# A change to a kernel

A Trainium2 kernel in Tile. Each change is traced through the code before it is run; then its result is given, and at the end why.

## The inputs

From the reference program:

~~~python
D_MODEL = 1024
BATCH = 1
SEQ = 512
DEPTH = 1
CHUNK = 64
Q_BLOCK = 128
MLA_HEADS = 8
MLA_NOPE = 64
MLA_ROPE = 32
MLA_QK = MLA_NOPE + MLA_ROPE
MLA_V = 64
Q_LORA = 256
KV_LORA = 128
ROPE_BASE = 10000.0
CA_HEADS = 8
CA_HEAD_DIM = 64
LEFT_CHUNKS = 8
BAND = (LEFT_CHUNKS + 1) * CHUNK
MAX_REL = 256
MLA_WIDTH = MLA_HEADS * MLA_V
CA_WIDTH = CA_HEADS * CA_HEAD_DIM
IN_WIDTHS = (Q_LORA, KV_LORA, MLA_ROPE, CA_WIDTH, CA_WIDTH, CA_WIDTH, D_MODEL, D_MODEL)
IN_WIDTH = Q_LORA + KV_LORA + MLA_ROPE + 3 * CA_WIDTH + 2 * D_MODEL
N_GROUPS = 4
EXPERTS_PER_GROUP = 8
N_EXPERTS = N_GROUPS * EXPERTS_PER_GROUP
TOP_K = 2
EXPERT_FF = 256
NORM_EPS = 1e-6
NEG_INF = -1e30
N_MOD = 6
DEPTH_2 = 2
N_HEADS = 8
HEAD_DIM = D_MODEL // N_HEADS
IDX_HEADS = 8
IDX_DIM = 64
IDX_TOPK_MAX = 256
N_KV_GROUPS = 2
HEADS_PER_GROUP = N_HEADS // N_KV_GROUPS
CMP_LEN = 32
CMP_STRIDE = 16
CMP_HID = 256
SLC_BLK = 64
N_SLC_MAX = 16
WIN = 512
D_FF = 4 * D_MODEL
REL_BUCKETS = 32
Q_BLK = 128
def setup_inputs(seed=0):
    out = dict(first_inputs(seed))
    for name, value in second_inputs(seed + 1).items():
        if name != "x":
            out[name + "_2"] = value
    return out
def setup_inputs(seed=0):
    import zlib
    import numpy as np
    out = dict(_drawn_inputs(seed))
    spreads = {}
    factors = {'g_mix': 2.709,
     'g_q': 6.94,
     'g_kv': 2.857,
     'b_re': 3.14,
     'g_attn_2': 3.684,
     'g_mlp_2': 5.001,
     'a_g_q_lat_2': 4.937,
     'a_g_kv_lat_2': 8.0,
     'a_g_k_idx_2': 5.03,
     'g_kv_shared_2': 41.803,
     'cmp_pos_k_2': 5.766,
     'g_final_2': 31.525,
     'cmp_pos_v_2': 8.0}
    for name, (base, spread) in spreads.items():
        noise = np.random.default_rng([zlib.crc32(name.encode()), seed]).standard_normal(out[name].shape)
        drawn = base * np.exp(spread * noise) if base else spread * noise
        out[name] = __import__('jax').numpy.asarray(drawn.astype(out[name].dtype))
    for name, factor in factors.items():
        out[name] = (out[name] * factor).astype(out[name].dtype)
    return out
~~~

## The kernel

This version passes the check below. Parts that the changes do not touch are left out, as marked.

~~~python
import contextlib
import math
import numpy as np
import concourse.bass as bass
import concourse.tile as tile
from concourse import mybir
F32 = mybir.dt.float32
F32R = mybir.dt.float32r
I32 = mybir.dt.int32
AF = mybir.ActivationFunctionType
OP = mybir.AluOpType
AX = mybir.AxisListType
T = 512
D = 1024
KD = 8
NEG = -1.0e30
EPS = 1e-6
Y_OVER = 2048
Y_LAST = 1792
Y_ROWS = 2176
# ... lines 21 to 24 left out
class Kern:
# ... lines 26 to 28 left out
        self.A = A
# ... lines 30 to 35 left out
    def mm(self, ps, l, r, start, stop):
        return self.nc.tensor.matmul(ps, lhsT=l, rhs=r, start=start, stop=stop)
# ... lines 38 to 41 left out
    def split(self, src, hi, lo, scale=None, pool=False):
        nc = self.nc
        if scale is None:
            nc.scalar.copy(hi, src)
        else:
            nc.scalar.activation(out=hi, in_=src, func=AF.Copy, scale=scale)
        if pool:
            return nc.gpsimd.tensor_tensor(out=lo, in0=src, in1=fv(hi), op=OP.subtract)
        if scale is None:
            return nc.vector.tensor_tensor(out=lo, in0=src, in1=fv(hi), op=OP.subtract)
        return nc.vector.scalar_tensor_tensor(out=lo, in0=src, scalar=scale, in1=fv(hi), op0=OP.mult, op1=OP.subtract)
# ... lines 53 to 59 left out
        self.split(raw, hi, lo, pool=pool)
# ... lines 61 to 63 left out
    def wraw(self, name, c):
        src = self.A[name][c]
# ... lines 66 to 68 left out
    def bank(self, tag, shape=(128, T)):
        pool = {"mm": self.pmm, "s": self.pss, "t": self.pst, "o": self.pso}[tag]
        return pool.tile(list(shape), F32, tag=tag, name=tag)
# ... lines 72 to 95 left out
        for _ in self.proj_gen(*a, **kw):
# ... lines 97 to 114 left out
        ps = self.bank("o", (128, 4 * len(sqs)))
# ... lines 116 to 119 left out
    def nat_rstd(self, ps, n, exp=False):
# ... lines 121 to 136 left out
    def square(self, acc, src, rows=128, scale=1.0, pool=False):
# ... lines 138 to 151 left out
        st = Ctx()
        st.gain, st.both, st.acc, st.acc2, st.xh, st.xl = gain, both, None, None, [], []
# ... lines 154 to 156 left out
        st, x = self.nx, self.xT[:, k]
# ... lines 158 to 161 left out
        st.acc = self.square(st.acc, x)
# ... lines 163 to 165 left out
        st = self.nx
        st.nat = self.nat_rstd(self.sums([st.acc]), D, exp)
# ... lines 168 to 192 left out
    def transp(self, i, p):
        nc = self.nc
        n = 128 * (i + 1)
        ps = self.pst.tile([128, T], F32, tag="t", name="t")
# ... lines 197 to 199 left out
        pt = self.ph.tile([128, T], F32, tag="pt", name="pt", bufs=4)
        self.copy(pt[:, :n], ps[:, :n])
        return pt
    def copy(self, out, in_):
        self.cpi += 1
        if self.cpi % 3 == 0 and not self.act_copies:
            self.nc.vector.tensor_copy(out, in_)
        else:
            self.nc.scalar.copy(out, in_)
# ... lines 209 to 229 left out
    def run(self):
        tc, nc, A = self.tc, self.nc, self.A
# ... lines 232 to 250 left out
    def pools(self, ctx):
# ... lines 252 to 255 left out
        self.small = pool("small", 4)
# ... lines 257 to 262 left out
        self.ydr = pool("dram", 1, space=bass.MemoryType.DRAM).tile([Y_ROWS, D], F32, name="ydr")
    def phase(self, name):
        return self.tc.tile_pool(name=name, bufs=1)
    def X(self, name, dt=F32):
        return self.ar.tile([128, T], dt, tag="x", name=name, bufs=40)
    def XS(self, name, n, dt=F32):
        return [self.X(f"{name}{i}", dt) for i in range(n)]
    def O(self, name, dt=F32):
# ... lines 271 to 273 left out
    def P(self, tag, bufs, dt=F32):
        return self.ph.tile([128, T], dt, tag=tag, name=tag, bufs=bufs)
    def setup(self):
        nc, A, c = self.nc, self.A, self.const
        self.ident = c.tile([128, 128], F32, name="ident")
# ... lines 279 to 290 left out
    def trig(self):
        nc, A = self.nc, self.A
# ... lines 293 to 312 left out
    def warm(self, n):
        ps = self.bank("o", (128, 128))
        for _ in range(n):
            last = self.mm(ps, self.ones, self.ones, True, True)
# ... lines 317 to 337 left out
    def start(self):
        nc, A = self.nc, self.A
# ... lines 340 to 352 left out
        with self.phase("start") as self.ph:
# ... lines 354 to 380 left out
            for k in range(KD):
# ... lines 382 to 388 left out
                ins = nc.gpsimd.tensor_scalar(hf, xs[k], A1[:, k:k + 1], mod[:, k:k + 1], op0=OP.mult, op1=OP.add)
# ... lines 390 to 398 left out
    def pair_steps(self, prep, evac, at=1, lag=1):
# ... lines 400 to 424 left out
    def block1_mixer(self):
        nc, A = self.nc, self.A
# ... lines 427 to 432 left out
        with self.phase("mla") as self.ph:
# ... lines 434 to 452 left out
            self.split(kt[64:96], krh[64:96], krl[64:96])
# ... lines 454 to 457 left out
            def values(c):
                hi, lo = self.wload("w_vb", c)
                for t in range(4):
                    s = slice(128 * t, 128 * t + 128)
                    for kk in range(2):
                        k = 2 * c + kk
                        self.mm3(pv[t], hh[k][:, s], hl[k][:, s], hi[:, kk], lo[:, kk], k == 0, k == KD - 1)
            values(0)
            ps = self.sums([sqk, sqq])
            nat = self.small.tile([128, 8], F32, tag="nat8", name="nat8")
            v = self.small.tile([128, 8], F32, tag="v8", name="v8")
# ... lines 469 to 474 left out
            self.split(self.wraw("w_ukv", 0), wk, wkl)
            wk, wkl = wk[:, 0], wkl[:, 0]
            nc.vector.scalar_tensor_tensor(out=lat, in0=lat, scalar=gkv, in1=rk, op0=OP.mult, op1=OP.mult)
            self.split(lat, lath[2], latl[2])
            values(2)
            scale = 96.0 ** -0.5
            mq = self.X("mq")
            nc.vector.tensor_scalar(mq[0:64], rq[0:64], scale, None, op0=OP.mult)
            nc.vector.scalar_tensor_tensor(out=mq[R], in0=tr[R], scalar=scale, in1=rq[R], op0=OP.mult, op1=OP.mult)
            values(3)
            for t in range(4):
                nc.scalar.copy(vb[t], pv[t])
            va = self.XS("va", 4)
            for t in range(4):
# ... lines 489 to 491 left out
                nc.scalar.copy(va[t], ps)
# ... lines 493 to 495 left out
            kbuf = [(self.X("kh", F32R), self.X("kl", F32R)) for _ in range(3)]
            kbuf.append((self.P("kh", 1, F32R), self.P("kl", 1, F32R)))
            for pair in kbuf:
                for dst, src in zip(pair, (krh, krl)):
                    nc.gpsimd.tensor_scalar(dst[64:96], fv(src[64:96]), 1.0, 1.0, op0=OP.mult, op1=OP.mult)
            wq, wql = [self.ph.tile([128, 2, 512], F32R, name=f"wq{j}") for j in range(2)]
            def prep(hp):
                if hp % 2 == 0:
                    self.split(self.wraw("w_uq", hp // 2), wq, wql)
# ... lines 505 to 508 left out
                for e in range(2):
                    h = 2 * hp + e
                    kh, kl = kbuf[h % 4]
                    self.split(pk[64 * e:64 * e + 64], kh[0:64], kl[0:64])
# ... lines 513 to 519 left out
                    qh, ql = self.O("qh", F32R), self.O("ql", F32R)
                    self.split(qf[0:96], qh[0:96], ql[0:96], pool=False)
# ... lines 522 to 525 left out
            def ev_in(b, ps):
                if b < 6:
                    ev_qk(b + 2, ps)
                else:
                    g = self.X("gate")
                    nc.scalar.activation(out=g, in_=ps, func=AF.Tanh, scale=0.5)
# ... lines 532 to 535 left out
            self.pair_steps(prep, lambda hp, o: nc.scalar.copy(oa[hp], o), 3)
            for _ in ada:
                pass
        ob = [self.O(f"ob{i}") for i in range(4)]
        oh, ol = [None] * 8, [None] * 8
        def split_o(i, o):
            oh[i], ol[i] = self.X("oh", F32R), self.X("ol", F32R)
            self.split(o, oh[i], ol[i])
        self.np = 6
        with self.phase("band") as self.ph:
            def prep(hp):
                qh, ql, kh, kl = [self.X("qkb", F32R) for _ in range(4)]
                self.split(qkb[:, hp], qh, ql)
                self.split(qkb[:, 4 + hp], kh, kl)
                qs, ks, vs, ms = [], [], [], []
                for e in range(2):
                    h = 2 * hp + e
                    m = self.P("ms", 4)
                    nc.sync.dma_start(m, A["rel_bias"][h])
# ... lines 555 to 563 left out
            self.pair_steps(prep, lambda hp, o: nc.scalar.copy(ob[hp], o))
            for g in self.fillers:
                for _ in g:
                    pass
        self.fillers = []
        with self.phase("mixout") as self.ph:
            self.preload("w_in", 14)
            for i, o in enumerate(oa + ob):
                split_o(i, o)
            xT = self.xT = self.R("xT")
            nc.sync.dma_start(xT, A["x"].rearrange("k p t -> p k t"))
            mh, ml = [], []
            gb = []
            def ev_gate(b, ps):
                g = self.P("gb", 2)
                nc.scalar.activation(out=g, in_=ps, func=AF.Tanh, scale=0.5)
                gb.append(g)
            for m in range(8):
# ... lines 582 to 594 left out
                mh.append(self.O("mh", F32R))
                ml.append(self.P("ml", 8, F32R))
                self.split(part[0], mh[m], ml[m], 0.5)
# ... lines 598 to 612 left out
            self.early = {}
            self.proj_tr("w_out", range(8), mh, ml, ev_out)
            logits(7)
    def first_onehot(self, is_, iota, shape, name):
        nc = self.nc
        n = shape[-1]
        v = self.ph.tile(shape, F32, tag="fo", name="fo", bufs=2)
        nc.vector.scalar_tensor_tensor(out=v, in0=is_, scalar=-64.0, in1=iota, op0=OP.mult, op1=OP.add)
        m = self.ph.tile(shape[:2], F32, tag="fm", name="fm", bufs=2)
        nc.vector.tensor_reduce(out=m, in_=v, axis=AX.X, op=OP.min)
        oh = self.ph.tile(shape, F32, tag=name, name=name, bufs=1)
        nc.vector.tensor_tensor(out=oh, in0=v, in1=m.unsqueeze(2).broadcast_to(shape), op=OP.is_equal)
        return oh
    def moe_prelude(self):
# ... lines 627 to 631 left out
        wr, ws = [self.X(n)[:, 0:288].rearrange("p (k e) -> p k e", e=36) for n in ("wrout", "wshift")]
        nc.sync.dma_start(wr, self.A["w_route"])
        br = self.vec("b_route")
        self.mul(ws, wr, mod[:, 24:32].unsqueeze(2).broadcast_to((128, KD, 36)))
        self.mul(wr, wr, a2.unsqueeze(2).broadcast_to((128, KD, 36)))
        pb = self.bank("o", (128, 36))
        for k in range(KD):
            self.mm(pb, self.ones, ws[:, k], k == 0, k == KD - 1)
# ... lines 640 to 645 left out
        for half in range(2):
            for k in range(4):
                j = 4 * half + k
                nc.gpsimd.tensor_scalar(self.dgA[half][:, 128 * k:128 * k + 128], self.ident, a2[:, j:j + 1], 1.0, op0=OP.mult, op1=OP.mult)
    def clear(self, a, b):
        for r in range(2 * a, 2 * b):
            for half in range(2):
                self.nc.sync.dma_start(self.ydr[128 * r:128 * r + 128, 512 * half:512 * half + 512], self.zero)
    def early_expert(self, e, part):
        nc = self.nc
        if part == 0:
            gu = []
            for k in range(KD):
                gu.append(self.X("we"))
                nc.sync.dma_start(gu[k], self.A["w_gu"][e, k // 2][:, k % 2])
            self.early[e] = [gu, None]
            return
        dn = [[self.O("we") for _ in range(2)] for _ in range(2)]
        for f in range(2):
            for half in range(2):
                nc.sync.dma_start(dn[f][half], self.A["w_dn"][e, f][:, 512 * half:512 * half + 512])
        self.early[e][1] = lambda f, half: dn[f][half]
    def tokens_natural(self):
        nc, tc = self.nc, self.tc
        out = self.h2n = [[[None, None] for _ in range(4)] for _ in range(2)]
        parts = [(half, t) for half in range(2) for t in range(4)]
        rn = self.nx.nat
        ps, full = [], []
        def products(n):
            half, t = parts[n]
            pt = self.bank(("mm", "mm", "s", "t", "s", "t", "s", "t")[n])
            for k in range(4):
                b = slice(128 * k, 128 * k + 128)
                self.last = self.mm(pt[:, b], self.xT[:, 4 * half + k, 128 * t:128 * t + 128], self.dgA[half][:, b], True, True)
            ps.append(pt)
        def upper(n):
            half, t = parts[n]
            out[0][t][half], out[1][t][half] = hi, _ = self.X("h2h", F32R), self.X("h2l", F32R)
            nc.scalar.activation(out=hi, in_=ps[n], func=AF.Copy, scale=rn[:, t:t + 1])
            if n in (2, 3):
                full.append(self.X("h2"))
                nc.scalar.activation(out=full[-1], in_=ps[n], func=AF.Copy, scale=rn[:, t:t + 1])
# ... lines 688 to 691 left out
        def early(n):
            with tc.issue_after(self.subs[n].ins):
                self.lower(ps[n], rn[:, n:n + 1], out[0][n][0], out[1][n][0])
        upper(0)
        early(0)
        for n in range(2, 6):
            products(n)
        with tc.issue_after(self.exps[0].ins):
# ... lines 700 to 703 left out
        with tc.issue_after(self.last.ins):
            self.warmed = self.warm(12)
        yield
        early(1)
        with tc.issue_after(self.exps[1].ins):
# ... lines 709 to 711 left out
        with tc.issue_after(self.behind.ins):
# ... lines 713 to 721 left out
    def route(self, rn, pl):
        nc, ph, st = self.nc, self.ph, self.rt
        io = self.vec("k_iota")
        tri = ph.tile([128, 128], F32, name="tri")
        nc.sync.dma_start(tri, self.A["k_tri"])
# ... lines 727 to 735 left out
        def soft(src, n, name):
            m = t4(name + "m")
            nc.vector.tensor_reduce(out=m, in_=src, axis=AX.X, op=OP.max)
            e = tl(name + "e", n)
            self.subs.append(nc.vector.tensor_tensor(out=e, in0=src, in1=bc(m, n), op=OP.subtract))
            self.exps.append(nc.scalar.activation(out=e, in_=e, func=AF.Exp))
            return e
        def total(e, name):
            z = t4(name)
            nc.vector.tensor_reduce(out=z, in_=e, axis=AX.X, op=OP.add)
            return z
        def best(e, n, name):
            mx = t4(name + "x")
            nc.vector.tensor_reduce(out=mx, in_=e, axis=AX.X, op=OP.max)
# ... lines 750 to 757 left out
        es = tl("es", 8)
        for t in range(4):
            nc.vector.tensor_tensor(out=prod[:, t], in0=el[:, t], in1=goh[:, t].unsqueeze(2).broadcast_to((128, 4, 8)), op=OP.mult)
            nc.vector.tensor_reduce(out=es[:, t], in_=prod[:, t].rearrange("p g e -> p e g"), axis=AX.X, op=OP.add)
        ee = soft(es, 8, "e")
# ... lines 763 to 768 left out
        for j, oh in enumerate((o1, o2)):
# ... lines 770 to 779 left out
        ps = self.bank("o", (128, 5, 32))
        with self.tc.issue_after(self.warmed.ins):
# ... lines 782 to 794 left out
        wts = ph.tile([128, 4, 2], F32, name="wts")
        nc.vector.tensor_tensor(out=wts[:, :, 0], in0=m1, in1=den, op=OP.mult)
        nc.vector.tensor_tensor(out=wts[:, :, 1], in0=m2, in1=den, op=OP.mult)
        cw = tl("cw", 32)
        tmp = tl("tmp32", 32)
        nc.vector.tensor_tensor(out=cw, in0=R[0], in1=bc(wts[:, :, 0], 32), op=OP.mult)
        nc.vector.tensor_tensor(out=tmp, in0=R[1], in1=bc(wts[:, :, 1], 32), op=OP.mult)
        nc.vector.tensor_tensor(out=cw, in0=cw, in1=tmp, op=OP.add)
        yield
        st.pos, st.cw = tl("pos1", 32), cw
# ... lines 805 to 816 left out
        for j, s in enumerate((1, 2, 4, 8, 16)):
# ... lines 818 to 825 left out
        nc.vector.tensor_reduce(out=ebs[:, 0:16], in_=eb, axis=AX.X, op=OP.add)
# ... lines 827 to 830 left out
        nc.vector.tensor_reduce(out=ebs[:, 16:17], in_=npair, axis=AX.X, op=OP.add)
        ids = ph.tile([1, 17], I32, name="ids")
        nc.vector.tensor_copy(ids, ebs)
        yield
        so = ph.tile([128, 32], F32, name="so")
        nc.vector.tensor_tensor(out=so, in0=cur, in1=nb, op=OP.subtract)
        nc.vector.tensor_scalar(so, so, 64.0, -64.0, op0=OP.mult, op1=OP.add)
        slot = tl("slot", 32)
        nc.vector.tensor_tensor(out=slot, in0=pos, in1=so.unsqueeze(1).broadcast_to((128, 4, 32)), op=OP.add)
# ... lines 840 to 842 left out
        oslot = ph.tile([128, 4, 2], F32, name="oslot")
        for j in range(2):
            nc.vector.tensor_tensor(out=tmp, in0=slot, in1=R[j], op=OP.mult)
            nc.vector.tensor_reduce(out=oslot[:, :, j], in_=tmp, axis=AX.X, op=OP.add)
        nc.vector.tensor_scalar(oslot, oslot, -1.0, None, op0=OP.add)
        st.oslot, st.wts, st.ids = oslot, wts, ids
        lane = ph.tile([128, 2], F32, name="lane")
        wr = ph.tile([128, 16, 3], F32, name="wrf")
        nc.vector.tensor_tensor(out=tmp.rearrange("p t n -> p (t n)"), in0=self.ident, in1=self.io, op=OP.mult)
        nc.vector.tensor_reduce(out=lane[:, 0:1], in_=tmp.rearrange("p t n -> p (t n)"), axis=AX.X, op=OP.add)
        nc.vector.tensor_scalar(lane[:, 1:2], lane[:, 0:1], 2.0, None, op0=OP.mult)
        nc.vector.tensor_scalar(wr[:, :, 0], self.io[:, 0:16], 256.0, lane[:, 1:2], op0=OP.mult, op1=OP.add)
        nc.vector.tensor_scalar(lane[64:128, 0:1], lane[64:128, 0:1], -64.0, None, op0=OP.add)
        for e in range(2):
            p = slice(64 * e, 64 * e + 64)
            nc.vector.tensor_scalar(wr[p, :, 1], cnt.rearrange("p (q e) -> p q e", e=2)[p, :, e], lane[p, 0:1], 8192.0, op0=OP.is_le, op1=OP.mult)
        nc.vector.tensor_tensor(out=wr[:, :, 0], in0=wr[:, :, 0], in1=wr[:, :, 1], op=OP.add)
        nc.vector.tensor_scalar(wr[:, :, 1], wr[:, :, 0], 1.0, None, op0=OP.add)
        st.wrow = ph.tile([128, 16, 2], I32, name="wrow")
        nc.vector.tensor_copy(st.wrow, wr[:, :, 0:2])
        row = tl("row", 32)
        nc.vector.scalar_tensor_tensor(out=row, in0=self.io[:, 0:32].unsqueeze(1).broadcast_to((128, 4, 32)), scalar=64.0, in1=pos, op0=OP.mult, op1=OP.add)
        yrow, over, hit = [ph.tile([128, 4, 2], F32, name=n) for n in ("yrow", "over", "hit")]
        for j in range(2):
            nc.vector.tensor_tensor(out=tmp, in0=row, in1=R[j], op=OP.mult)
            nc.vector.tensor_reduce(out=yrow[:, :, j], in_=tmp, axis=AX.X, op=OP.add)
        nc.vector.tensor_scalar(hit, oslot, 128.0, None, op0=OP.is_lt)
        nc.vector.scalar_tensor_tensor(out=over, in0=oslot, scalar=float(Y_OVER - Y_LAST), in1=hit, op0=OP.add, op1=OP.mult)
        nc.vector.tensor_scalar(over, over, float(Y_LAST), None, op0=OP.add)
        nc.vector.tensor_tensor(out=over, in0=over, in1=yrow, op=OP.subtract)
# ... lines 873 to 880 stand in the diff
        gu, dn = [], []
        for c in range(4):
            w = self.ph.tile([128, 2, 512], F32, tag="wm", name="wm", bufs=12)
            nc.sync.dma_start(w, self.A["w_gu"][s, c].rearrange("a p k n -> p (a k) n"))
            gu += [w[:, 0], w[:, 1]]
        for f in range(2):
            w = self.ph.tile([128, 2, 512], F32, tag="wm", name="wm", bufs=12)
            nc.sync.dma_start(w.rearrange("p h n -> p (h n)"), self.A["w_dn"][s, f].rearrange("a p n -> p (a n)"))
            dn.append(w)
        return gu, lambda f, half: dn[f][:, half]
    def up(self, st, q, load):
        nc, ph = self.nc, self.ph
        ws = [load(e) for e in st.es[q]]
        ps = self.bank("s")
        c0 = 128 * q
        for k in range(KD):
            for e in range(2):
                self.mm(ps[64 * e:64 * e + 64], st.xg[k][:, c0 + 64 * e:c0 + 64 * e + 64], ws[e][0][k], k == 0, k == KD - 1)
        hid = ph.tile([128, 256], F32, tag="hid", name="hid", bufs=2)
        nc.scalar.activation(out=hid, in_=ps[:, 0:256], func=AF.Silu)
        nc.vector.tensor_tensor(out=hid, in0=hid, in1=ps[:, 256:512], op=OP.mult)
        return ws, hid
    def down(self, st, q, ws, hid):
        nc, ph = self.nc, self.ph
        pt = self.bank("o", (128, 2, 128))
        for f in range(2):
            nc.tensor.transpose(pt[:, f], hid[:, 128 * f:128 * f + 128], self.ident)
        ht = ph.tile([128, 2, 128], F32, tag="ht", name="ht", bufs=2)
        nc.scalar.copy(ht, pt)
        yh, yl = [], []
        for half in range(2):
            py = self.bank("t")
            for f in range(2):
                for e in range(2):
                    self.mm(py[64 * e:64 * e + 64], ht[:, f, 64 * e:64 * e + 64], ws[e][1](f, half), f == 0, f == 1)
            if st.row is not None:
                y = self.X("y")
                nc.scalar.copy(y, py)
                r = st.row + 128 * q
                if st.row < Y_LAST:
                    nc.gpsimd.indirect_dma_start(out=self.ydr.rearrange("n (f d) -> (n f) d", f=2), in_=y, in_offset=None,
                                                 out_offset=bass.IndirectOffsetOnAxis(ap=self.rt.wrow[:, r // 128, half:half + 1], axis=0),
                                                 bounds_check=2 * Y_ROWS - 1, oob_is_err=False)
                else:
                    nc.scalar.dma_start(self.ydr[r:r + 128, 512 * half:512 * half + 512], y)
                continue
            h, l = [(self.O, self.X)[half](n, F32R) for n in ("yh", "yl")]
            self.split(py, h, l, st.ws[q])
            yh.append(h)
            yl.append(l)
        if yh:
            st.ys.append((yh, yl))
    def gather(self, st, parts, late=False):
        n = st.n
        for js in zip(parts[0::2], parts[1::2]) if late else ((j,) for j in parts):
            pss = [self.bank("mm", (128, 2, 256)) for _ in js]
            for e in range(2):
                for part in range(2):
                    for j, ps in zip(js, pss):
                        k = 2 * j + e
                        for t in range(4):
                            src = self.h2n[part][t][k // 4][:, 128 * (k % 4):128 * (k % 4) + 128]
                            self.mm(ps[:, e, :n], src, st.d[:, t, :n], t == 0 and part == 0, t == 3 and part == 1)
            for j, ps in zip(js, pss):
                g = self.X("xg").rearrange("p (e n) -> p e n", e=2)
                for e in range(2):
                    c = 24 + 2 * j + e
                    self.nc.scalar.activation(out=g[:, e, :n], in_=ps[:, e, :n], func=AF.Identity, bias=self.mod[:, c:c + 1])
                st.xg += [g[:, 0], g[:, 1]]
    def untranspose(self, st):
        nc = self.nc
        for q in range(len(st.es)):
            pt = self.bank("t")
            for t in range(4):
                nc.tensor.transpose(pt[:, 128 * t:128 * t + 128], st.dc[:, t, 128 * q:128 * q + 128], self.ident)
            dt = self.X("dt", F32R)
            nc.vector.tensor_scalar(dt, pt, 0.0, None, op0=OP.not_equal)
            w = self.small.tile([128, 1], F32, tag="cws", name="cws", bufs=4)
            junk = self.X("junk")
            nc.scalar.activation(out=junk, in_=pt, func=AF.Copy, accum_out=w)
            st.dts.append(dt)
            st.ws.append(w)
    def scatter(self, st, ks, done=None):
        nc = self.nc
        n = len(st.ys)
        for k in ks:
            ps = self.bank("mm")
            for i in range(n):
                for part in range(2):
                    self.mm(ps, st.ys[i][part][k // 4][:, 128 * (k % 4):128 * (k % 4) + 128], st.dts[i], i == 0 and part == 0, i == n - 1 and part == 1)
            nc.vector.scalar_tensor_tensor(out=self.xT[:, k], in0=ps, scalar=self.mod[:, 40 + k:41 + k], in1=self.xT[:, k], op0=OP.mult, op1=OP.add)
            if done:
                done(k)
    def unit(self, es, n, row):
        st = Ctx()
        st.es, st.n, st.row, st.xg, st.ys, st.dts, st.ws = es, n, row, [], [], [], []
        if n == 256:
            st.d = self.ph.tile([128, 4, n], F32R, tag="d", name="d", bufs=1)
            if row is None:
                st.dc = self.ph.tile([128, 4, n], F32, tag="dc", name="dc", bufs=1)
        else:
            st.d = self.O("d", F32R).rearrange("p (t n) -> p t n", t=4)
            if row is None:
                st.dc = self.O("dc").rearrange("p (t n) -> p t n", t=4)
        return st
    def base_unit(self, u, cuts=1):
        nc, r = self.nc, self.rt
        st = self.unit([[4 * u, 4 * u + 1], [4 * u + 2, 4 * u + 3]], 256, 256 * u if u < 7 else None)
        s4 = lambda ap: ap.rearrange("p t (e s) -> p t e s", e=4)
        f = (128, 4, 4, 64)
        fc = (128, 4 // cuts, 4, 64)
        io = self.io[:, 1:65].unsqueeze(1).unsqueeze(1).broadcast_to(fc)
        x = slice(4 * u, 4 * u + 4)
        for c in range(cuts):
            t = slice(4 // cuts * c, 4 // cuts * (c + 1))
            self.behind = nc.vector.tensor_tensor(out=s4(st.d)[:, t], in0=io, in1=r.pos[:, t, x].unsqueeze(3).broadcast_to(fc), op=OP.is_equal)
        if st.row is None:
            nc.vector.tensor_tensor(out=s4(st.dc), in0=s4(fv(st.d)), in1=r.cw[:, :, x].unsqueeze(3).broadcast_to(f), op=OP.mult)
        return st
    def over_unit(self, oslot, ids, row=None):
        nc, ph, wts = self.nc, self.ph, self.rt.wts
        es = [nc.values_load(ids[0:1, j:j + 1], engines=[mybir.EngineType.SP], min_val=0, max_val=31) for j in range(2)]
        st = self.unit([es], 128, row)
        for t in range(4):
            a = st.d[:, t, 0:128]
            if row is None:
                b = st.dc[:, t, 0:128]
                c = ph.tile([128, 128], F32, tag="oc", name="oc", bufs=2)
                for j, x in enumerate((b, c)):
                    nc.vector.tensor_scalar(x, self.io, oslot[:, t, j:j + 1], wts[:, t, j:j + 1], op0=OP.is_equal, op1=OP.mult)
                nc.vector.tensor_tensor(out=b, in0=b, in1=c, op=OP.add)
            c = ph.tile([128, 128], F32, tag="oc", name="oc", bufs=2)
# ... lines 1013 to 1039 stand in the diff
        nc.sync.dma_start(io, A["k_iota2"])
        r = self.rt = Ctx()
        self.norm_nat(exp=True)
        self.early_expert(2, 1)
        self.subs, self.exps = [], []
        nat = self.tokens_natural()
        next(nat)
        route = self.route(self.nx.nat, self.pl)
        next(route)
        next(nat)
        next(route)
        next(nat)
        while not hasattr(r, "pos"):
            next(route)
        st = self.base_unit(0, 4)
        next(nat)
        self.gather(st, range(4), True)
# ... lines 1057 to 1081 stand in the diff
        nc.vector.tensor_copy(os2, r.oslot)
        nc.vector.tensor_copy(ids2, r.ids[:, 0:16])
        with self.tc.For_i(0, n, 1):
            nc.vector.tensor_scalar(os2, os2, -128.0, None, op0=OP.add)
# ... lines 1086 to 1097 stand in the diff
        m = self.O("ms")
        self.nc.sync.dma_start(m, self.A["rel_bias_2"][h])
        self.nc.gpsimd.affine_select(out=m, in_=m, pattern=[[-1, T]], compare_op=OP.is_ge, fill=NEG, base=384, channel_multiplier=1)
        return m
    def pv(self, o, i, v, pt, start, stop):
        for j in range(i + 1):
            self.mm(o[:, 128 * i:128 * i + 128], v[j], pt[:, 128 * j:128 * j + 128], start and j == 0, stop and j == i)
    def norm_dsa(self):
        gf = self.vec("g_final")
        ga = self.vec("g_attn0")
        self.mul(ga, ga, gf)
        st = self.norm(ga, gf)
        self.gf = gf
        st.first = []
        for name, b in (("a_w_idx", 0), ("a_w_in", 0)):
            src = self.A[name][b]
            n = src.shape[2]
            raw = self.ph.tile(list(src.shape), F32, tag="wm", name="wm", bufs=12)
            self.nc.sync.dma_start(raw, src)
            w = []
            for half in range(2):
                w.append([self.X("wf", F32R)[:, 0:4 * n].rearrange("p (k n) -> p k n", k=4) for _ in range(2)])
                self.split(raw[:, 4 * half:4 * half + 4], *w[half], pool=True)
            st.first.append((self.bank("s"), n, w))
# ... lines 1122 to 1125 left out
    def dsa_first(self, k):
        st = self.nx
        for ps, n, w in st.first:
            hi, lo = w[k // 4]
            self.mm3(ps[:n], hi[:, k % 4], lo[:, k % 4], st.xh[k], st.xl[k], k == 0, k == KD - 1)
    def dsa(self):
        nc, A, xT, small = self.nc, self.A, self.xT, self.small
        st = self.nx
# ... lines 1134 to 1139 left out
        def s4(name, n=4):
            return small.tile([128, n], F32, tag=name, name=name, bufs=1)
        def ev_idx(b, ps):
            self.split(ps[0:64], kih[0:64], kil[0:64], gk[0:64])
            nc.scalar.copy(w8[0:8], ps[64:72])
            sq["k"] = self.square(None, ps[0:64], 64)
            nc.scalar.copy(kih[64:128], fv(kih[0:64]))
            nc.scalar.copy(kil[64:128], fv(kil[0:64]))
        def ev(b, ps):
            if b < 2:
                nc.scalar.activation(out=cq[b], in_=ps, func=AF.Copy, scale=gq[:, b:b + 1])
                self.split(cq[b], cqh[b], cql[b])
                sq["q"] = self.square(sq.get("q"), ps)
            else:
                nc.scalar.copy(kf, ps)
# ... lines 1155 to 1165 left out
        def factors(*parts):
            w = 4 * len(parts)
            v, f = s4("fv" + str(w), w), s4("f" + str(w), w)
            for j, (src, n) in enumerate(parts):
                nc.vector.scalar_tensor_tensor(out=v[:, 4 * j:4 * j + 4], in0=src, scalar=1.0 / n, in1=rr2, op0=OP.mult, op1=OP.mult)
# ... lines 1171 to 1175 left out
        self.dsa_first(KD - 1)
# ... lines 1177 to 1181 left out
        pt = self.bank("o", (128, 4, 8))
        for t in range(4):
            nc.tensor.transpose(pt[:, t], w8[0:8, 128 * t:128 * t + 128], self.ident[0:8, 0:8])
        nc.vector.tensor_copy(wi, pt)
# ... lines 1186 to 1188 left out
        for _ in range(3):
# ... lines 1190 to 1192 left out
        for b in range(4):
# ... lines 1194 to 1197 left out
            self.split(ps, qih[b], qil[b])
            if b == 1:
                for _ in proj:
                    pass
        ps = self.sums([sq["q"], sq["v"]])
# ... lines 1203 to 1208 left out
        def index_step(i, hp):
            n = 128 * (i + 1)
            q = slice(128 * i, 128 * i + 128)
            def a():
                ss = [self.bank("mm" if i == 1 else ("s", "t")[hp % 2]) for _ in range(2)]
                for x, k, first, last in ((qih, kih, True, False), (qih, kil, False, False), (qil, kih, False, True)):
                    for e in range(2):
                        r = slice(64 * e, 64 * e + 64)
                        self.mm(ss[e][:, :n], x[hp][r, q], k[r, :n], first, last)
# ... lines 1218 to 1236 left out
        def topk(i):
# ... lines 1238 to 1241 left out
            else:
                with self.tc.issue_after(last[i + 1].ins):
                    self.mul(sc[:, :n], sc[:, :n], rki[:, :n])
            for r in range(16):
                m8 = small.tile([128, 8], F32, tag="m8", name="m8")
# ... lines 1247 to 1251 left out
            last[i] = nc.vector.tensor_scalar(sb[:, :n], sc[:, :n], -2.0e38, NEG, op0=OP.is_gt, op1=OP.mult)
            yield
        def rounds(i, n=16):
            if i not in best:
                best[i] = topk(i)
            for _ in range(n):
                next(best[i], None)
        best, last = {}, {}
# ... lines 1260 to 1266 left out
        self.split(kf, kvh, kvl, pool=True)
        for b in range(2):
            nc.vector.scalar_tensor_tensor(out=cq[b], in0=cq[b], scalar=128.0 ** -0.5, in1=rq, op0=OP.mult, op1=OP.mult)
            cqh[b], cql[b] = self.X("cqh", F32R), self.X("cql", F32R)
            self.split(cq[b], cqh[b], cql[b])
# ... lines 1272 to 1274 left out
        def query_step(h):
            def a():
# ... lines 1277 to 1284 left out
                if h < 3:
                    self.split(pq, qh, ql)
                else:
                    f = self.P("qf", 2)
                    nc.scalar.copy(f, pq)
                    self.split(f, qh, ql, pool=True)
# ... lines 1291 to 1297 left out
            def c(pa):
                af = self.P("qf", 2)
                nc.scalar.copy(af, pa)
                qa[h] = self.X("qah", F32R), self.X("qal", F32R)
                self.split(af, *qa[h], pool=True)
            return a, b, c
        self.pipe([query_step(h) for h in range(8)], 1)
        pt = self.bank("t")
        for t in range(4):
            nc.tensor.transpose(pt[:, 128 * t:128 * t + 128], kf[:, 128 * t:128 * t + 128], self.ident)
        cn = self.X("cn")
        nc.scalar.copy(cn, pt)
# ... lines 1310 to 1313 left out
        def step(i, h, after):
# ... lines 1315 to 1326 left out
            def c(pt):
# ... lines 1328 to 1330 left out
                for j in range(i + 1):
                    self.mm(o, cnat[j], pt[:, 128 * j:128 * j + 128], j == 0, j == i)
                if h % 4 == 3:
                    x = ot[i, h // 4] = self.X("oth", F32R), self.X("otl", F32R)
                    f = self.P("qf", 2)
                    nc.scalar.copy(f, os[i])
                    self.split(f, *x, pool=True)
# ... lines 1338 to 1344 left out
        for h in range(8):
# ... lines 1346 to 1353 left out
            self.split(po, oh[h], ol[h])
        self.norm(self.vec("g_mlp0"))
        with self.tc.issue_after(last[1].ins):
            rb1 = self.bcast_rows(r1)
            for k in range(KD):
# ... lines 1359 to 1363 left out
    def mlp(self, l):
        nc, xT = self.nc, self.xT
        st = self.nx
# ... lines 1367 to 1369 left out
        else:
            xn = [[None] * 2 for _ in range(4)]
        def hook1():
            st.nat = self.nat_rstd(self.sums([st.acc]), D)
            if l == 1:
                st.rn2 = self.small.tile([128, 4], F32, tag="rn2", name="rn2")
                self.mul(st.rn2, st.nat, st.nat)
        def hook2():
# ... lines 1378 to 1382 left out
            for t in range(4):
                for half in range(2):
                    pt = self.bank("t")
                    for k in range(4):
                        nc.tensor.transpose(pt[:, 128 * k:128 * k + 128], xT[:, 4 * half + k, 128 * t:128 * t + 128], self.ident)
                    a = self.O("xn")
                    nc.scalar.copy(a, pt)
                    xn[t][half] = a
        if l == 1:
            gf = self.ph.tile([128, D], F32, name="gf")
            g = self.A["g_final_2"]
            nc.sync.dma_start(gf, bass.AP(tensor=g.tensor, offset=g.offset, ap=[[0, 128], [1, D]]))
            ss = self.small.tile([128, 8], F32, tag="ssf", name="ssf")
        def finish(t0, t1):
            n = t1 - t0
            s4 = self.small.tile([128, n], F32, tag="s4", name="s4")
            v = ss[:, 2 * t0:2 * t1].rearrange("p (t h) -> p t h", h=2)
            nc.vector.tensor_tensor(out=s4, in0=v[:, :, 0], in1=v[:, :, 1], op=OP.add)
            y = self.small.tile([128, n], F32, tag="y4", name="y4")
            self.col_rstd(s4, y, D)
            for t in range(t0, t1):
                a, b = xn[t]
                nc.scalar.activation(out=a, in_=a, func=AF.Copy, scale=y[:, t - t0:t - t0 + 1])
# ... lines 1406 to 1408 left out
        for q in range(4):
            hh, hl = [], []
            def ev_up(b, ps):
# ... lines 1412 to 1415 left out
                self.split(r, a, c)
                hh.append(a)
                hl.append(c)
            up = self.proj_gen(f"w_up{l}", range(8 * q, 8 * q + 8), xh, xl, ev_up)
            for n, _ in enumerate(up):
# ... lines 1421 to 1433 left out
            else:
                for half in range(2):
                    last = q == 3 and half == 1
                    ps = [self.bank(g) for g in "sstt"]
                    for cc in ((0,), (1,), (2, 3)) if last else ((0,), (1,), (2,), (3,)):
# ... lines 1439 to 1458 left out
    def shared_kv(self):
        nc, A, ph = self.nc, self.A, self.ph
        st = self.nx
        xh, xl = st.xh, st.xl
        raw, kh, kl = {}, {}, {}
        def ev(b, ps):
# ... lines 1465 to 1467 left out
            else:
# ... lines 1469 to 1471 left out
                self.split(f, kh[b], kl[b], pool=True)
        pos = ph.tile([128, 2, 32], F32, name="pos")
        nc.sync.dma_start(pos, A["cmp_pos"])
        self.proj_tr("w_kv", [0, 1, 2, 3], xh, xl, ev, banks=("mm", "s"), hooks=((0, self.norm_nat), (1, self.norm_rb)))
        ss = []
        for j in range(2):
            s = ph.tile([128, 32, 2, 32], F32, tag="st", name="st", bufs=2)
# ... lines 1479 to 1499 left out
        def values(j):
            w = [self.wload("w_kvv", 2 * j + c) for c in range(2)]
            for t in range(4):
                ps = self.bank("mm")
                s = slice(128 * t, 128 * t + 128)
                for k in range(KD):
                    hi, lo = w[k // 4]
                    self.mm3(ps[:, :256], xh[k][:, s], xl[k][:, s], hi[:, k % 4], lo[:, k % 4], k == 0, k == KD - 1)
                nc.scalar.activation(out=vs[t][:, 256 * j:256 * j + 256], in_=ps[:, :256], func=AF.Copy, scale=st.nat[:, t:t + 1])
        values(0)
        pt = self.bank("t", (128, 2, 128))
        for f in range(2):
            nc.tensor.transpose(pt[:, f], hc[:, 128 * f:128 * f + 128], self.ident)
        ht = ph.tile([128, 2, 128], F32, name="hct")
        nc.scalar.copy(ht, pt)
        w2 = [self.wraw("cmp_w2", j) for j in range(2)]
        values(1)
        kc = self.rbp.tile([128, 64], F32, tag="kc", name="kc", bufs=1)
        pk = self.bank("o", (128, 64))
        for f in range(2):
            self.mm(pk, w2[0][:, f], ht[:, f, 0:64], f == 0, f == 1)
# ... lines 1521 to 1533 left out
    def nsa(self, rb, kc, vc, kh, kl, vs):
        nc, A, xT, ph = self.nc, self.A, self.xT, self.ph
# ... lines 1536 to 1558 left out
        pt = self.bank("o", (128, 4, 24))
# ... lines 1560 to 1645 left out
    half = 16
# ... lines 1647 to 1742 left out
~~~

## The check

Each version is built for the chip and then run in the instruction-level simulator with its race detector on. The run must end, and the outputs must be finite and agree with the reference within bounds. A version can fail by a data race, a semaphore race, a deadlock, NaN or inf, wrong values, a read of memory that it has not written, or a refusal by the build. The simulator fills memory that was never written with NaN and refuses most reads of bytes that still belong to an earlier tile. Tile gives a tile its slot at its first write; tiles of one tag take their slots in the order in which the code first writes them, while other ready work may be reordered; a deadlock over slots is found when the kernel is built.

## Change 1, to the kernel above

~~~diff
--- before.py
+++ after.py
@@ -873,8 +873,9 @@
         nc.vector.tensor_scalar(hit, oslot, 0.0, None, op0=OP.is_ge)
         nc.vector.tensor_tensor(out=over, in0=over, in1=hit, op=OP.mult)
         nc.vector.tensor_tensor(out=yrow, in0=yrow, in1=over, op=OP.add)
-        st.yrow = ph.tile([128, 4, 2], I32, name="yrowi")
-        nc.vector.tensor_copy(st.yrow, yrow)
+        st.yrow = [ph.tile([128, 4, 2], I32, name=f"yrowi{h}") for h in range(2)]
+        for h in range(2):
+            nc.vector.tensor_scalar(st.yrow[h], yrow, 2.0, float(h), op0=OP.mult, op1=OP.add)
     def load_expert(self, e):
         nc = self.nc
         s = bass.ds(e, 1) if not isinstance(e, int) else slice(e, e + 1)
@@ -1013,27 +1014,35 @@
             nc.vector.tensor_scalar(c, self.io, oslot[:, t, 0:1], None, op0=OP.is_equal)
             nc.vector.scalar_tensor_tensor(out=a, in0=self.io, scalar=oslot[:, t, 1:2], in1=c, op0=OP.is_equal, op1=OP.add)
         return st
-    def combine(self):
+    def combine(self, behind):
         nc, r = self.nc, self.rt
+        ydr = self.ydr.rearrange("n (f d) -> (n f) d", f=2)
+        mark = self.small.tile([128, 1], F32, tag="mark", name="mark", bufs=1)
+        last = nc.gpsimd.tensor_copy(mark, behind)
         zs = []
-        for t in range(4):
-            y = []
-            for j in range(2):
-                w = self.ph.tile([128, 2, 512], F32, tag="wm", name="yg", bufs=12).rearrange("p h n -> p (h n)")
-                nc.gpsimd.indirect_dma_start(out=w, out_offset=None, in_=self.ydr[:, :],
-                                             in_offset=bass.IndirectOffsetOnAxis(ap=r.yrow[:, t, j:j + 1], axis=0))
-                y.append(w)
-            nc.scalar.activation(out=y[0], in_=y[0], func=AF.Copy, scale=r.wts[:, t, 0:1])
-            nc.vector.scalar_tensor_tensor(out=y[1], in0=y[1], scalar=r.wts[:, t, 1:2], in1=y[0], op0=OP.mult, op1=OP.add)
-            zs.append(y[1])
+        for h in range(2):
+            z = []
+            for t in range(4):
+                y = []
+                for j in range(2):
+                    y.append(self.X("yg"))
+                    with self.tc.issue_after(last.ins):
+                        nc.gpsimd.indirect_dma_start(out=y[j], out_offset=None, in_=ydr,
+                                                     in_offset=bass.IndirectOffsetOnAxis(ap=r.yrow[h][:, t, j:j + 1], axis=0))
+                nc.scalar.activation(out=y[0], in_=y[0], func=AF.Copy, scale=r.wts[:, t, 0:1])
+                nc.vector.scalar_tensor_tensor(out=y[1], in0=y[1], scalar=r.wts[:, t, 1:2], in1=y[0], op0=OP.mult, op1=OP.add)
+                z.append(y[1])
+            zs.append(z)
         return zs
-    def add_combined(self, zs):
+    def add_combined(self, zs, done=None):
         nc = self.nc
         for k in range(KD):
             pt = self.bank("mm")
             for t in range(4):
-                nc.tensor.transpose(pt[:, 128 * t:128 * t + 128], zs[t][:, 128 * k:128 * k + 128], self.ident)
+                nc.tensor.transpose(pt[:, 128 * t:128 * t + 128], zs[k // 4][t][:, 128 * (k % 4):128 * (k % 4) + 128], self.ident)
             nc.vector.scalar_tensor_tensor(out=self.xT[:, k], in0=pt, scalar=self.mod[:, 40 + k:41 + k], in1=self.xT[:, k], op0=OP.mult, op1=OP.add)
+            if done:
+                done(k)
     def moe(self, done=None):
         nc, A, ph, xT = self.nc, self.A, self.ph, self.xT
         io = self.io = ph.tile([128, 128], F32, name="io128")
@@ -1057,25 +1066,23 @@
         for _ in route:
             pass
         units = [0, None] + list(range(1, 8))
-        for j, u in enumerate(units):
+        load = lambda e: self.early.pop(e) if isinstance(e, int) and e in self.early else self.load_expert(e)
+        for j, u in enumerate(units[1:] + [7]):
             m = len(st.es)
             if st.row is None:
                 self.untranspose(st)
-            nxt = None
-            if j + 1 < len(units):
-                u = units[j + 1]
-                nxt = self.over_unit(r.oslot, r.ids, Y_OVER) if u is None else self.base_unit(u)
+                break
+            nxt = self.over_unit(r.oslot, r.ids, Y_OVER) if u is None else self.base_unit(u)
             for q in range(m):
-                x = self.up(st, q, lambda e: self.early.pop(e) if isinstance(e, int) and e in self.early else self.load_expert(e))
-                if nxt is not None:
-                    self.gather(nxt, range(4 // m * q, 4 // m * (q + 1)))
+                x = self.up(st, q, load)
+                self.gather(nxt, range(4 // m * q, 4 // m * (q + 1)))
                 self.down(st, q, *x)
-                if nxt is None and q == 0:
-                    zs = self.combine()
-            prev, st = st, nxt
-            if done and j == len(units) - 2:
-                self.norm_dsa()
-        self.add_combined(zs)
+            st = nxt
+        if done:
+            self.norm_dsa()
+        self.down(st, 0, *self.up(st, 0, load))
+        ws = [self.load_expert(e) for e in st.es[1]]
+        behind = ws[1][0][0][:, 0:1]
         n = nc.values_load(r.ids[0:1, 16:17], min_val=0, max_val=7)
         os2 = ph.tile([128, 4, 2], F32, name="os2")
         ids2 = ph.tile([1, 16], I32, name="ids2")
@@ -1086,12 +1093,15 @@
             t = ph.tile([1, 16], I32, name="idst")
             nc.vector.tensor_copy(t[:, 0:14], ids2[:, 2:16])
             nc.vector.tensor_copy(ids2[:, 0:14], t[:, 0:14])
-            st = self.over_unit(os2, ids2)
-            self.gather(st, range(4))
-            self.untranspose(st)
-            self.down(st, 0, *self.up(st, 0, self.load_expert))
-            self.scatter(st, range(KD))
-        self.scatter(prev, range(KD), done)
+            so = self.over_unit(os2, ids2)
+            self.gather(so, range(4))
+            self.untranspose(so)
+            self.down(so, 0, *self.up(so, 0, self.load_expert))
+            self.scatter(so, range(KD))
+        self.down(st, 1, *self.up(st, 1, lambda e: ws.pop(0)))
+        zs = self.combine(behind)
+        self.scatter(st, range(KD))
+        self.add_combined(zs, done)
     def mul(self, out, a, b):
         self.nc.vector.tensor_tensor(out=out, in0=a, in1=b, op=OP.mult)
     def bias_master(self, h):
~~~

### Trace

1. The diff by hunk.
 - Hunk 1 (`route`): the int tile `st.yrow` becomes two tiles `yrowi0` and `yrowi1` holding `2*yrow + h`.
 - Hunk 2 (`combine`, `add_combined`): a `mark` tile and a GpSimd copy are added. Gathers become half rows into tag "x" tiles instead of "wm" tiles. `zs` becomes `zs[h][t]`, and a `done` callback is added.
 - Hunk 3 (`moe`): the unit loop breaks at unit 7. `norm_dsa` and quarter 0 of unit 7 follow. The experts of quarter 1 are then loaded into `ws` (tag "wm"), ahead of the `For_i`.
 - Hunk 4: the loop body uses `so`. After the loop come `down`/`up` of quarter 1, `combine`, `scatter` and `add_combined`.

2. Hunk 1, values. `tensor_scalar(st.yrow[h], yrow, 2.0, float(h), mult, add)` reads `yrow` in fp32 and writes int32. `Y_ROWS` is 2176, so the largest index is 2*2175+1 = 4351, far below the 2^24 up to which the Trainium skill (VectorE page) calls the fp32 computation exact. The view `"n (f d) -> (n f) d", f=2` has 4352 rows of 512. Row 2n+h is columns 512h to 512h+511 of token row n, the same view that `down` scatters into. This closes in favour of the code.

3. Hunk 2, shapes. `self.X("yg")` is [128, 512] F32, the width of one view row. `zs[k // 4][t][:, 128 * (k % 4):...]` with k = 0, 4, 7 gives half 0 columns 0, half 1 columns 0, half 1 columns 384, matching the old `zs[t][:, 128*k]`. The `mark` copy is GpSimd SBUF to SBUF, both F32 [128, 1]. Its source `behind` is `gu[0]` of the second expert, column 0, written by the first `dma_start` of that load. It is legal and written before the read.

4. Hunk 3, loop trips. `units[1:] + [7]` is None, 1, 2, ..., 7, 7, nine trips.
 - Trip 0 has `st` = unit 0 and builds the overflow unit.
 - Trip 4 has `st` = unit 3 and builds unit 4.
 - Trip 7 has `st` = unit 6 and builds unit 7.
 - Trip 8 has `st` = unit 7 with `st.row` None (u < 7 is false), so it runs `untranspose` and breaks.

 No unit is skipped or done twice, and the last 7 is never built. In trip 0, `m` is 2 and the gather ranges are (0,1) and (2,3); for the overflow unit `m` is 1 and the range is 0 to 3. This closes.

5. Unit 7, quarter 0. `es` is [[28, 29], [30, 31]]. `self.up(st, 0, load)` loads experts 28 and 29. `load_expert` makes four tiles for `w_gu` (`for c in range(4)`) and two for `w_dn` (`for f in range(2)`), all `tag="wm", ... bufs=12`. That is 6 per expert and 12 per pair. `up` and `down(st, 0, ...)` are the last readers of these, so all 12 are free once `down`'s matmuls end.

6. The preload. `ws = [self.load_expert(e) for e in st.es[1]]` calls `load_expert(30)` and `load_expert(31)`. Twelve more "wm" tiles are first written here, by DMAs placed before the loop. With `bufs=12` they take every slot of the tag.
 The two `raw` tiles of `norm_dsa`, also "wm", come earlier in code order and are read by their splits, so they free themselves.

7. Who reads `ws` last? The gate/up tiles are read by `self.up(st, 1, lambda e: ws.pop(0))` and the down tiles by `ws[e][1](f, half)` inside `self.down(st, 1, ...)`. Both are written after `with self.tc.For_i(0, n, 1):`. `behind`, one of those tiles, is also read by `nc.gpsimd.tensor_copy(mark, behind)` in `combine`, again after the loop. So none of the 12 slots is released before the loop ends.

8. Does the loop body need "wm" slots? It has `self.down(so, 0, *self.up(so, 0, self.load_expert))`. `up` runs `ws = [load(e) for e in st.es[q]]` over `so.es[0]`, two runtime expert ids. `load_expert` takes the `bass.ds(e, 1)` branch and allocates from the same `self.ph`, tag "wm", bufs 12. That asks for 12 tiles in the body, and the first `dma_start` into `w` needs one slot.
 Free slots at that point: 12 - 12 = 0.

9. Can scheduling escape this? The readers that would free the slots (`up(st, 1)`, `down(st, 1)`) stand after the loop, and they write tiles of tags that the body's `up` and `down` write too (the banks "s", "o" and "t", and `hid`); tiles of one tag are first written in code order, so these readers cannot run before the body. Could the body's tiles take their slots before `ws`? The `ws` DMAs come first in code, and tiles of one tag are first written in that order. The body therefore waits for a slot released only after the loop, and the loop cannot end while its body waits.
 A trip count `n` of 0 at run time does not help, since the body is scheduled and given slots when the kernel is built.

10. Comparison with the earlier form. There, the units' `up`/`down` all ended before the loop. The only "wm" tiles after the last load were the 8 `yg` tiles of `combine`: those were read by `add_combined`, which also stood before the loop. So nothing held "wm" slots across the loop and the body could take 12. The move of `up(st, 1)` below the loop, with its loads left above, is what creates the cycle.

11. Remaining places.
 - `st.xg` of unit 7 holds 4 tag "x" tiles across the loop and `h2n` holds 16 of 40. `norm_dsa` adds 8 `wf`, and two `dt` are held: 30 from printed lines. The body's own `xg` is 4 more, plus `dt`, `junk` and `yl`. The rest of the norm's tiles stand in left-out lines, so the exact total cannot be formed.
 - `cws` has bufs 4: unit 7 holds one across the loop and the body needs one, which fits.
 - `st.dc` of the 256 unit is read by `untranspose` before the loop; the body's `O("d")` and `O("dc")` are other tags.
 - The gathers of `ydr` come after the scatters in code and touch the same DRAM tile, so Tile orders them.
 - `scatter(st, range(KD))` followed by `add_combined(zs, done)` updates every `xT[:, k]` once each, and `done(k)` follows the final add.

12. Weighing. The index arithmetic, unit order and gathers hold up. The "wm" tag has 12 slots; `ws` holds 12 across `For_i`, and the body asks for 12 more that can only come from readers behind the loop. This is certain on every schedule and met while the kernel is built, before any value is computed. The forecast is a deadlock over slots.

Verdict before the run: it deadlocks (chance of passing: 4 in 100).

### Result

The version deadlocked.

~~~text
DeadlockException: Deadlock detected!
Tile wm_6430 (needed by I-6274, BassTileLoopBlock from kernel.py::1091) is waiting for a slot of tag 'wm' (without tag= or offset=, a tile's tag is its name) of pool 'moe' (bufs=12); all of that tag's slots are held by wm_6232, wm_6234, wm_6236, wm_6238, wm_6240, wm_6242, wm_6244, wm_6246, wm_6248, wm_6250, wm_6252, wm_6254.
If the tiles on a line above must be live at the same time, raise bufs= for their tag or give some of them another tag.
  line 1749, in kernel: with tile.TileContext(nc) as tc:
~~~

## Trying a fix

Steps 6 to 9 found this. The twelve named holders, wm_6232 to wm_6254, are the `ws` tiles; wm_6430 belongs to the body's `load_expert`. Their readers, including the `mark` copy of `behind`, must precede `For_i`; moving only `up`/`down` would leave `behind` holding one slot.

~~~diff
--- before.py
+++ after.py
@@ -1083,5 +1083,6 @@
         self.down(st, 0, *self.up(st, 0, load))
         ws = [self.load_expert(e) for e in st.es[1]]
-        behind = ws[1][0][0][:, 0:1]
+        self.down(st, 1, *self.up(st, 1, lambda e: ws.pop(0)))
+        behind = fv(st.ys[1][1][1][:, 0:1])
         n = nc.values_load(r.ids[0:1, 16:17], min_val=0, max_val=7)
         os2 = ph.tile([128, 4, 2], F32, name="os2")
@@ -1099,5 +1100,4 @@
             self.down(so, 0, *self.up(so, 0, self.load_expert))
             self.scatter(so, range(KD))
-        self.down(st, 1, *self.up(st, 1, lambda e: ws.pop(0)))
         zs = self.combine(behind)
         self.scatter(st, range(KD))
~~~

All twelve `ws` tiles now have their last reader before `For_i`, so the body can take twelve. `behind` is quarter 1's `yl`, a tag "x" tile that `scatter` needs after the loop anyway. Printed "x" holders across the loop are 16 `h2n`, 8 `wf`, 2 `dt` and 4 `yh`/`yl`: 30, with a body peak of 6. That equals the passing version. Left-out norm lines and the gathers' ordering after the loop remain the risks, and they look small. Chance of passing: 82 in 100.

The patched version passed the check.

The run confirms that no slot deadlock is left; the patched version was not run on a chip. The patch cures the fault for the check. "must precede `For_i`" is too strong: the `ws` loads could instead stand below the loop. The reader of `behind` alone is also no proven deadlock: the `mark` copy needs nothing from the loop, and ready work may be reordered. That form was not run. Given up are quarter 1's work behind the loop and gathers gated by the last expert's load, since `behind` now comes from quarter 1's `yl`. The two edits were not run apart.

## Why change 1 failed

The deciding rule is the language's: tiles of one tag share its `bufs` slots, and a slot is released after its tile's last accessor. The message shows the holders, but not that release rule. Before the change, both quarters of unit 7 ran `up` and `down` ahead of the loop and `combine` and `add_combined` also stood there, so no `wm` tile was held across it.

On a chip. The build stops while the instructions are being ordered, so no program exists and nothing reaches a chip.

The trace in hindsight. The trace's forecast was right, by the real cause: steps 6 to 9 hold.

Step 10 is false: "The only "wm" tiles after the last load were the 8 `yg` tiles". The old `combine` ran at `q == 0`, before quarter 1 loaded its 12. "those were read by `add_combined`" holds for the four `y[1]` tiles; the four `y[0]` end in `combine`.

Step 11 is false: "30 from printed lines". Quarter 0's `down` also leaves two `X` tiles (half 1 of `yh`, `yl`) until `scatter`, so 4 + 16 + 8 + 2 + 2 = 32. Its list for the body, "plus `dt`, `junk` and `yl`", likewise leaves out the body's half-1 `yh`, also an `X` tile.

The patched version holds 30 there, because quarter 1's `up` frees the four `xg` tiles before the loop and its `down` adds two. It passed, so tag "x" suffices for that version. For the 32 of the failing version the total rests on left-out lines and stays open.

The failing run settles that the body's slots are demanded at build time, as step 9 held.

To carry over. When a change leaves loads before a `For_i` but moves their readers behind it, add the slots held across the loop to the number of tiles that its body asks for from the same tag and compare the sum with `bufs`.
